# A change to a kernel

A Trainium2 kernel in Tile for eight cores. Each change is traced through the code before it is run; then its result is given, and at the end why.

## The inputs

From the reference program:

~~~python
D_MODEL = 2048
BATCH = 1
SEQ = 256
DEPTH = 2
GRID_W = 64
CTX_LEN = 256
HEAD_DIM = 128
BLOCK = 128
ROPE_THETA = 10000.0
EPS = 1e-6
NEG_INF = -1e30
A_HEADS = 8
A_KV_HEADS = 2
A_GROUP = A_HEADS // A_KV_HEADS
WINDOW = 128
A_WIDTH = A_HEADS * HEAD_DIM
A_KV = A_KV_HEADS * HEAD_DIM
B_WIDTH = 1024
HYENA_ORDER = 2
HYENA_BANDS = 16
HYENA_EMB = 1 + 2 * HYENA_BANDS
HYENA_HID = 64
SHORT_CONV = 3
DECAY_TARGET = 1e-2
DECAY_MAX = abs(math.log(DECAY_TARGET)) / 0.3
DECAY_MIN = abs(math.log(DECAY_TARGET)) / 1.5
C_HEADS = 8
C_KV_HEADS = 2
C_GROUP = C_HEADS // C_KV_HEADS
C_WIDTH = C_HEADS * HEAD_DIM
C_KV = C_KV_HEADS * HEAD_DIM
M_HEADS = 8
Q_LORA = 512
KV_LORA = 256
NOPE_DIM = 128
ROPE_DIM = 64
V_DIM = 128
QK_DIM = NOPE_DIM + ROPE_DIM
M_WIDTH = M_HEADS * V_DIM
BRANCH = A_WIDTH + B_WIDTH
EVEN_SPLIT = (A_WIDTH, A_KV, A_KV, 3 * B_WIDTH, BRANCH)
ODD_SPLIT = (C_WIDTH, C_KV, C_KV, Q_LORA, KV_LORA, ROPE_DIM, BRANCH)
EVEN_IN = sum(EVEN_SPLIT)
~~~

The reference program's inputs, by name, type and shape, before any split over the cores:

~~~text
x: bfloat16 [1, 256, 2048]
c: bfloat16 [1, 2048]
ctx: bfloat16 [1, 256, 2048]
c_ctx: bfloat16 [2048]
ada_w: bfloat16 [2, 2048, 6144]
ada_b: bfloat16 [2, 6144]
norm_g: bfloat16 [2, 2048]
w_out: bfloat16 [2, 2048, 2048]
ev_w_in: bfloat16 [1, 2048, 6656]
ev_qn_g: bfloat16 [1, 128]
ev_kn_g: bfloat16 [1, 128]
ev_sink: bfloat16 [1, 8]
ev_conv_w: bfloat16 [1, 3, 3072]
ev_conv_b: bfloat16 [1, 3072]
hy_w1: bfloat16 [1, 33, 64]
hy_b1: bfloat16 [1, 64]
hy_f1: bfloat16 [1, 64]
hy_w2: bfloat16 [1, 64, 64]
hy_b2: bfloat16 [1, 64]
hy_f2: bfloat16 [1, 64]
hy_w3: bfloat16 [1, 64, 4096]
hy_bias: bfloat16 [1, 2, 1024]
od_w_in: bfloat16 [1, 2048, 4416]
od_qn_g: bfloat16 [1, 128]
od_kn_g: bfloat16 [1, 128]
od_cq_g: bfloat16 [1, 512]
od_ckv_g: bfloat16 [1, 256]
od_wuq: bfloat16 [1, 512, 1536]
od_wukv: bfloat16 [1, 256, 2048]
od_mq_g: bfloat16 [1, 192]
od_mk_g: bfloat16 [1, 192]
~~~

## The kernel

This version passes the check below. Parts that the changes do not touch are left out, as marked.

~~~python
import math
import numpy as np
import ml_dtypes
import concourse.bass as bass
from concourse import mybir
BF = mybir.dt.bfloat16
F32 = mybir.dt.float32
FR = mybir.dt.float32r
ALU = mybir.AluOpType
ACT = mybir.ActivationFunctionType
AX = mybir.AxisListType
CB = ("core_a", "core_b", "hbm")
G8 = [list(range(8))]
EPS = 1e-6
L = 256
def input_shard_spec():
    return {
        "w_out": (None, None, CB),
        "od_wuq": (None, None, CB),
        "od_wukv": (None, None, CB),
        "ev_sink": (None, CB),
    }
def _tables():
    t = {}
    def rope(n_rot):
        pos = np.arange(L)
        row, col = (pos // 64).astype(np.float32), (pos % 64).astype(np.float32)
        nf = n_rot // 4
        inv = (10000.0 ** (-np.arange(nf, dtype=np.float32) / nf)).astype(np.float32)
        ang = np.concatenate([row[:, None] * inv, col[:, None] * inv], -1).astype(np.float32)
        c, s = np.cos(ang).T, np.sin(ang).T
        return np.stack([np.concatenate([c, c], 0), np.concatenate([s, s], 0)], 1).astype(np.float32)
# ... lines 33 to 38 left out
    def perm(n):
        h = n // 2
        p = np.zeros((n, n), np.float32)
        for d in range(h):
            p[d, d + h] = -1.0
            p[d + h, d] = 1.0
        return p.T.copy()
# ... lines 46 to 66 left out
    deltas = np.linspace(dmax, dmin, 1024).astype(np.float32)
    dec = np.exp(-tp[:, None] * deltas[None, :])
    t["decay"] = np.ascontiguousarray(dec.reshape(2, 128, 1024).transpose(1, 0, 2)).astype(np.float32)
    q = np.arange(L)
    m = np.where(np.abs(q[:, None] - q[None, :]) <= 128, 0.0, -1e30)
# ... lines 72 to 74 left out
def kernel(tc, ins, outs):
    nc = tc.nc
    V, S, P, T, DQ = nc.vector, nc.scalar, nc.gpsimd, nc.tensor, nc.sync
    pid = nc.partition_id()
    tabs = {k: nc.inline_tensor(v, name="tab_" + k) for k, v in _tables().items()}
    ds = bass.ds
    import contextlib
    es = contextlib.ExitStack()
    with es:
# ... lines 84 to 86 left out
        def next_phase(name):
            if phase[0] is not None:
                phase[0].__exit__(None, None, None)
            phase[0] = tc.sbuf_pool(name=name, bufs=1, reuse_waits="tile") if name else None
            if name:
                phase[1] = phase[0].__enter__()
        next_phase("p1")
        accp = es.enter_context(tc.psum_pool(name="accp", bufs=4))
        up = es.enter_context(tc.psum_pool(name="up", bufs=1))
        mp = es.enter_context(tc.psum_pool(name="mp", bufs=2))
        def acc(shape=(128, 512), dt=F32):
            return accp.tile(list(shape), dt, name="acc", tag="acc")
        def misc(shape=(128, 512), dt=F32):
            return mp.tile(list(shape), dt, name="misc", tag="misc")
        def mm(out, lhsT, rhs, start, stop):
            T.matmul(out, lhsT, rhs, start=start, stop=stop)
        def warm(n):
            pw = misc()
            for i in range(n):
                mm(pw[:], wo0[0][:, 0, 0:128], wo0[0][:, 0:2, :].rearrange("p a n -> p (a n)"), True, True)
        def tmp(shape, dt, tag, bufs=None):
            return phase[1].tile(list(shape), dt, name=tag, tag=tag, bufs=bufs)
        I32 = mybir.dt.int32
        def weave(*gs):
            gs = list(gs)
            while gs:
                for g in list(gs):
                    if next(g, gs) is gs:
                        gs.remove(g)
        def rsqrt_g(dst, src, scale, n, p=128, its=2):
            if scale is None:
                x = src
            else:
                x = tmp((128, n), F32, f"rsx{n}", 2)[0:p]
                yield V.tensor_scalar(x, src, scale, EPS, op0=ALU.mult, op1=ALU.add)
            i = tmp((128, n), I32, f"rsi{n}", 2)[0:p]
            yield V.tensor_scalar(i, x.bitcast(I32), 1, None, op0=ALU.logical_shift_right)
            yield V.tensor_scalar(dst.bitcast(I32), i, -1.0, float(0x5F3759DF), op0=ALU.mult, op1=ALU.add)
            V.tensor_scalar(x, x, -0.5, None, op0=ALU.mult)
            a = tmp((128, n), F32, f"rsa{n}", 2)[0:p]
            for _ in range(its):
                yield V.tensor_tensor(a, dst, x, op=ALU.mult)
                yield V.tensor_tensor(a, a, dst, op=ALU.mult)
                yield V.scalar_tensor_tensor(dst, a, 1.5, dst, op0=ALU.add, op1=ALU.mult)
        def rsqrt(*a, **k):
            weave(rsqrt_g(*a, **k))
        def gathers(items):
            with tc.collective(replica_groups=G8, shared_outs=[d for d, _ in items], sems=len(items)) as cc:
                for i, (d, s) in enumerate(items):
                    cc.remote_dma_broadcast_einops(d, s, remote_sem=cc.sems[i], repeat="R p f -> S p R f")
                for i, (d, s) in enumerate(items):
                    cc.wait_inc(cc.sems[i], 16, acquire=[d])
        EN = mybir.EngineType
        man = tc.manual_schedule(engines={EN.SP, EN.PE, EN.DVE, EN.Activation})
        man.__enter__()
        kvh = pid // 4
        tb = pid % 4
        def after(dst, src):
            DQ.dma_start(out=dst[0:1, 0, 0:2], in_=src[0:1, 0, 0:2])
        hv = cp.tile([4, 64], BF, name="hv")
        for i, k in enumerate(("hy_b1", "hy_f1", "hy_b2", "hy_f2")):
            S.dma_start(out=hv[i:i + 1, :], in_=ins[k][:, :])
        hw2 = tmp((64, 64), BF, "hw2")
        S.dma_start(out=hw2[:], in_=ins["hy_w2"][0])
        zf = tmp((33, 256), F32, "zf")
        S.dma_start(out=zf[:], in_=tabs["zfeat"][:, :])
        hw1 = tmp((33, 64), BF, "hw1")
        S.dma_start(out=hw1[:], in_=ins["hy_w1"][0])
        xo = tmp((128, 4, 256), BF, "xo")
        for s, nm in enumerate(("x", "ctx")):
            DQ.dma_start(out=xo[:, 2 * s:2 * s + 2, :], in_=ins[nm][0].rearrange("(a p) n -> p a n", p=128)[:, :, ds(pid * 256, 256)])
        ident = cp.tile([128, 128], F32, name="ident")
        DQ.dma_start(out=ident[:], in_=tabs["ident"][:, :])
        adaw = {}
        def load_ada(l, part, hold=False):
            w = wp.tile([128, 16, 256], BF, name=f"ada{l}{part}", tag="ada", bufs=2)
            if hold:
                V.tensor_copy(w[0:1, 0, 0:4], ss[0:1, :])
            DQ.dma_start(out=w[:], in_=ins["ada_w"][l].rearrange("(k p) n -> p k n", p=128)[:, :, ds(pid * 256 + part * 2048, 256)])
            adaw[l, part] = w
        vb = cp.tile([32, 128], BF, name="vb")
        V.memset(vb[:], 0.0)
        ones_m = cp.tile([128, 128], F32, name="ones_m")
        V.memset(ones_m[:], 1.0)
        ones128 = cp.tile([128, 128], FR, name="ones128")
        V.tensor_scalar(ones128[:], ones_m[:], 1.0 / 128, None, op0=ALU.mult)
        ones1 = cp.tile([128, 128], FR, name="ones1")
        V.tensor_copy(ones1[:], ones_m[:])
        onesb = cp.tile([128, 128], BF, name="onesb")
        V.memset(onesb[:], 1.0)
        ss = cp.tile([128, 4], F32, name="ss")
# ... lines 178 to 180 left out
        identb = cp.tile([128, 128], BF, name="identb")
        crow = cp.tile([32, 128], BF, name="crow")
        P.dma_start(out=crow[0:16, :], in_=ins["c"][0].rearrange("(k p) -> k p", p=128))
        P.dma_start(out=crow[16:32, :], in_=ins["c_ctx"][:].rearrange("(k p) -> k p", p=128))
        va = cp.tile([8, 256], BF, name="va")
        P.dma_start(out=va[0:6, :], in_=ins["ada_b"].rearrange("l (t n) -> (l t) n", t=3)[:, ds(pid * 256, 256)])
        P.dma_start(out=va[6:8, :], in_=ins["norm_g"][:, ds(pid * 256, 256)])
        load_ada(0, 1)
        rows = {}
        def vrow(name, src, n, w=128):
            r = sum(x[1] for x in rows.values())
            rows[name] = (r, n)
            DQ.dma_start(out=vb[r:r + n, 0:w], in_=src)
        wev = ins["ev_w_in"][0].rearrange("(k p) n -> p k n", p=128)
        W0 = {}
        def w4(name, shape=(128, 16, 128)):
            return wp.tile(list(shape), BF, name=name, tag="w4", bufs=6)
        def load_w0(name, off, hold=None):
            w = w4("w0" + name)
            if hold is not None:
                after(w, hold)
            DQ.dma_start(out=w[:], in_=wev[:, :, ds(off, 128)])
            W0[name] = w
        HYO = 1536
        load_ada(0, 0, hold=True)
        vrow("cw", ins["ev_conv_w"].rearrange("o t (s n) -> (o t s) n", s=3)[:, ds(pid * 128, 128)], 9)
        vrow("cb", ins["ev_conv_b"].rearrange("o (s n) -> (o s) n", s=3)[:, ds(pid * 128, 128)], 3)
        vrow("hb", ins["hy_bias"][0][:, ds(pid * 128, 128)], 2)
        vrow("eq", ins["ev_qn_g"][:, :], 1)
        vrow("ek", ins["ev_kn_g"][:, :], 1)
        load_w0("z", pid * 128 + HYO + 2048)
        hw3 = tmp((64, 4, 128), BF, "hw3")
        dec = tmp((128, 2, 128), F32, "dec")
        vrow("oq", ins["od_qn_g"][:, :], 1)
        vrow("ok", ins["od_kn_g"][:, :], 1)
        vrow("cq", ins["od_cq_g"][0].rearrange("(a b) -> a b", b=128), 4)
        vrow("ckv", ins["od_ckv_g"][0].rearrange("(a b) -> a b", b=128), 2)
        vrow("mqn", ins["od_mq_g"][:, 0:128], 1)
        vrow("mkn", ins["od_mk_g"][:, 0:128], 1)
        vrow("mqr", ins["od_mq_g"][:, 128:192], 1, 64)
        vrow("mkr", ins["od_mk_g"][:, 128:192], 1, 64)
        U0 = {(c, hl): wp.tile([128, 8, 512], BF, name=f"U0{c}{hl}", tag="u0" + "abcd"[2 * c + hl]) for c in range(2) for hl in range(2)}
        wod = ins["od_w_in"][0].rearrange("(k p) n -> p k n", p=128)
        w1a = [wp.tile([128, 4, 1024], BF, name=f"w1a{i}") for i in range(2)]
        def load_w1a(i):
            if i > 1:
                w1a.append(wp.tile([128, 4, 1024], BF, name=f"w1a{i}", tag=f"ob{i - 2}"))
            DQ.dma_start(out=w1a[i][:], in_=wod[:, 4 * i:4 * i + 4, 1024:2048])
        def w0tail():
            DQ.dma_start(out=hw3[:], in_=ins["hy_w3"][0].rearrange("h (o n) -> h o n", o=4)[:, :, ds(pid * 128, 128)])
            DQ.dma_start(out=dec[:], in_=tabs["decay"][:, :, ds(pid * 128, 128)])
            W0["x2"] = w4("w0x2")
            V.tensor_copy(W0["x2"][0:1, 0, 0:2], us[1, 1][0:1, 0:2])
            DQ.dma_start(out=W0["x2"][:], in_=wev[:, :, ds(pid * 128 + HYO + 1024, 128)])
            DQ.dma_start(out=dft[:].bitcast(F32), in_=tabs["dft"][:, :, :])
            DQ.dma_start(out=idft[:].bitcast(F32), in_=tabs["idft"][:, :, :])
            load_w0("gb", pid * 128 + 5632)
            load_w0("q", pid * 128)
            load_w0("k", kvh * 128 + 1024)
            load_w0("v", kvh * 128 + 1280)
            DQ.dma_start(out=r128x[:], in_=tabs["rope128x"][:, :, ds(tb * 128, 128)])
            DQ.dma_start(out=perm[:], in_=tabs["perm128"][:, :])
            DQ.dma_start(out=r128[:], in_=tabs["rope128"][:, :, :])
            DQ.dma_start(out=sink[:], in_=ins["ev_sink"][:, :].to_broadcast([128, 1]))
            DQ.dma_start(out=mask[:], in_=tabs["mask"][:, :, :])
            load_w0("ga", pid * 128 + 4608)
            load_ada(0, 2)
            load_ada(1, 1)
            for i in (1, 0):
                R["wo0"].insert(0, w4(f"wo0{i}", (128, 8, 256)))
                DQ.dma_start(out=R["wo0"][0][:], in_=ins["w_out"][0].rearrange("(k p) n -> p k n", p=128)[:, 8 * i:8 * i + 8, :])
            load_w1a(0)
        R = {"wo0": []}
        dft = wp.tile([128, 2, 512], FR, name="dft", tag="dft")
        idft = wp.tile([128, 4, 256], FR, name="idft", tag="idft")
        r128x = cp.tile([128, 2, 128], F32, name="r128x")
        perm = cp.tile([128, 128], F32, name="perm")
        r128 = cp.tile([128, 2, 256], F32, name="r128")
        sink = cp.tile([128, 1], BF, name="sink")
        mask = cp.tile([128, 2, 256], BF, name="mask")
        def stat_gather(ssl, name):
            SG = cp.tile([128, 8, 4], F32, name="SG" + name)
            gathers([(SG[:], ssl)])
            tot = cp.tile([128, 4], F32, name="tot" + name)
            V.tensor_reduce(tot[:], SG[:].rearrange("p r i -> p i r"), axis=AX.X, op=ALU.add)
            r = cp.tile([128, 4], F32, name="rst" + name)
            rsqrt(r[:], tot[:], 1.0 / 2048, 4)
            return r
        def rows_bc(r, n=4, out=None):
            pb = out if out is not None else misc((128, 512))
            for i in range(n):
                dh = tmp((128, 128), BF, "rdh", 4)
                S.activation(dh[:], identb[:], ACT.Copy, scale=r[:, i:i + 1])
                dl = tmp((128, 128), BF, "rdl", 4)
                V.scalar_tensor_tensor(dl[:], identb[:], r[:, i:i + 1], dh[:], op0=ALU.mult, op1=ALU.subtract)
                mm(pb[:, i * 128:(i + 1) * 128], onesb[:], dh[:], True, False)
                mm(pb[:, i * 128:(i + 1) * 128], onesb[:], dl[:], False, True)
            return pb
        V.tensor_copy(identb[:], ident[:])
        pc = misc((128, 32), BF)
        T.transpose(pc[:], crow[:], identb[0:32, 0:32])
        cs = tmp((128, 32), F32, "cs")
        S.activation(cs[:], pc[:], ACT.Silu)
        scb = cp.tile([128, 2, 2, 16], BF, name="scb")
        V.tensor_copy(scb[:, 0].rearrange("p s k -> p (s k)"), cs[:])
        V.tensor_tensor(scb[:, 1].rearrange("p s k -> p (s k)"), cs[:], scb[:, 0].rearrange("p s k -> p (s k)"), op=ALU.subtract)
        xown = cp.tile([128, 2, 512], BF, name="xown")
        pxo = misc((128, 2, 512), BF)
        for c in range(2):
            for i in range(4):
                T.transpose(pxo[:, c, i * 128:(i + 1) * 128], xo[:, i, c * 128:(c + 1) * 128], identb[:])
        V.tensor_copy(xown[:], pxo[:])
        pva = misc((128, 2, 8), BF)
        for c in range(2):
            T.transpose(pva[:, c, :], va[:, c * 128:(c + 1) * 128], identb[0:8, 0:8])
        phv = misc((64, 4), BF)
        T.transpose(phv[:], hv[:], identb[0:4, 0:4])
        pa01 = acc((128, 2, 2, 2))
        for c in range(2):
            for k in range(16):
                mm(pa01[:, c], adaw[0, 1][:, k, c * 128:(c + 1) * 128], scb[:, :, :, k], k == 0, k == 15)
        adar = {}
        def ada(l, part):
            ada_post(l, part, ada_mm(l, part))
        def ada_mm(l, part, pa=None):
            pa = misc((128, 2, 2, 2)) if pa is None else pa
            for c in range(2):
                for k in range(16):
                    mm(pa[:, c], adaw[l, part][:, k, c * 128:(c + 1) * 128], scb[:, :, :, k], k == 0, k == 15)
            return pa
        def ada_post(l, part, pa):
            s = tmp((128, 2, 2), F32, "adas", 2)
            r = cp.tile([128, 2, 2], F32, name=f"adar{l}{part}")
            V.tensor_copy(s[:], pa[:, :, 1, :])
            for c in range(2):
                V.scalar_tensor_tensor(r[:, c, :], pa[:, c, 0, :], vaT[:, c, 3 * l + part:3 * l + part + 1], s[:, c, :], op0=ALU.add, op1=ALU.add)
            if part == 1:
                for c in range(2):
                    V.tensor_scalar(r[:, c, :], r[:, c, :], 1.0, vaT[:, c, 6 + l:7 + l], op0=ALU.add, op1=ALU.mult)
            adar[l, part] = r
        TWO_PI = 2 * math.pi
# ... lines 322 to 324 left out
        MAGIC = 12582912.0
        def sin_layer(ps, bi, fi):
            a = tmp((64, 256), F32, "sina")
            V.tensor_scalar(a[:], ps, hvT[:, bi:bi + 1], hvT[:, fi:fi + 1], op0=ALU.add, op1=ALU.mult)
            n = tmp((64, 256), F32, "sinn")
            V.tensor_scalar(n[:], a[:], 1.0 / TWO_PI, MAGIC, op0=ALU.mult, op1=ALU.add)
            V.tensor_scalar(n[:], n[:], MAGIC, None, op0=ALU.subtract)
            for cc_ in (C1, C2, C3):
                V.scalar_tensor_tensor(a[:], n[:], -cc_, a[:], op0=ALU.mult, op1=ALU.add)
            V.tensor_scalar(a[:], a[:], 3.1415925, -3.1415925, op0=ALU.min, op1=ALU.max)
            h = tmp((64, 256), F32, "sinh", 2)
            S.activation(h[:], a[:], ACT.Sin)
            return h
        SG = cp.tile([128, 8, 4], F32, name="SG0")
        gathers([(SG[:], ss[:])])
        vaT = cp.tile([128, 2, 8], F32, name="vaT")
        hvT = cp.tile([64, 4], F32, name="hvT")
        hw1f = tmp((33, 64), F32, "hw1f")
        V.tensor_copy(hw1f[:], hw1[:])
        hw2f = tmp((64, 64), F32, "hw2f")
        V.tensor_copy(hw2f[:], hw2[:])
        def warm0(n):
            pw = misc()
            for _ in range(n):
                mm(pw[:], xo[:, 0, 0:128], xo[:, 0:2, :].rearrange("p a n -> p (a n)"), True, True)
        p1 = misc((64, 256))
        mm(p1[:], hw1f[:], zf[:], True, True)
        warm0(1)
        pa00 = acc((128, 2, 2, 2))
        ada_mm(0, 0, pa00)
        xa = tmp((128, 2, 512), F32, "xa")
        tot = cp.tile([128, 4], F32, name="tot0")
        rst = cp.tile([128, 4], F32, name="rst0")
        def fill_x():
            yield V.tensor_copy(hvT[:], phv[:])
            yield
            yield
            yield
            yield V.tensor_copy(vaT[:], pva[:])
            yield ada_post(0, 1, pa01)
        V.tensor_reduce(tot[:], SG[:].rearrange("p r i -> p i r"), axis=AX.X, op=ALU.add)
        weave(rsqrt_g(rst[:], tot[:], 1.0 / 2048, 4), fill_x())
        prb = acc()
        rl0 = tmp((128, 4), F32, "rl0")
        rh0 = tmp((128, 4), BF, "rh0")
        V.tensor_copy(rh0[:], rst[:])
        dhl = tmp((128, 2, 4, 128), BF, "dhl0")
        for i in range(4):
            V.tensor_scalar(dhl[:, 0, i, :], identb[:], rst[:, i:i + 1], None, op0=ALU.mult)
            if i == 0:
                V.tensor_tensor(rl0[:], rst[:], rh0[:], op=ALU.subtract)
        for i in range(4):
            if i % 2 == 0:
                S.activation(dhl[:, 1, i, :], identb[:], ACT.Copy, scale=rl0[:, i:i + 1])
            else:
                V.tensor_scalar(dhl[:, 1, i, :], identb[:], rl0[:, i:i + 1], None, op0=ALU.mult)
        for h in range(2):
            mm(prb[:], onesb[:], dhl[:, h].rearrange("p i n -> p (i n)"), h == 0, h == 1)
        ada_post(0, 0, pa00)
        for c in range(2):
            for s in range(2):
                sl = slice(s * 256, s * 256 + 256)
                V.scalar_tensor_tensor(xa[:, c, sl], xown[:, c, sl], adar[0, 1][:, c, s:s + 1], prb[:, sl], op0=ALU.mult, op1=ALU.mult)
        us = {}
        for c in range(2):
            for hl in range(2):
                us[c, hl] = tmp((128, 512), BF, f"us{c}{hl}")
            for s in range(2):
                sl = slice(s * 256, s * 256 + 256)
                S.activation(us[c, 0][:, sl], xa[:, c, sl], ACT.Identity, bias=adar[0, 0][:, c, s:s + 1])
            if c == 0:
                W0["x1"] = w4("w0x1")
                V.tensor_copy(W0["x1"][0:1, 0, 0:2], us[0, 0][0:1, 0:2])
                DQ.dma_start(out=W0["x1"][:], in_=wev[:, :, ds(pid * 128 + HYO, 128)])
            for s in range(2):
                sl = slice(s * 256, s * 256 + 256)
                V.scalar_tensor_tensor(us[c, 1][:, sl], xa[:, c, sl], adar[0, 0][:, c, s:s + 1], us[c, 0][:, sl], op0=ALU.add, op1=ALU.subtract)
        gathers([(U0[c, hl][:], us[c, hl][:]) for c in range(2) for hl in range(2)])
        w0tail()
        h1 = sin_layer(p1[:], 0, 1)
        wo0 = R["wo0"]
        def utile():
            return [up.tile([128, 2, 2, 128], F32, name=f"u{i}", tag=f"u{i}") for i in range(2)]
        PIECES = [(c, hl) for c in range(2) for hl in range(2)]
        def piece(ps, nm, pi, last=3, first=0):
            c, hl = PIECES[pi]
            for R in range(8):
                mm(ps[:], W0[nm][:, 2 * R + c, :], U0[c, hl][:, R, :], pi == first and R == 0, pi == last and R == 7)
        pz, px1, px2, pgb = acc(), acc(), acc(), acc()
        piece(pz, "z", 0)
        p2 = misc((64, 256))
        mm(p2[:], hw2f[:], h1[:], True, True)
        piece(px1, "x1", 0)
        h2 = sin_layer(p2[:], 2, 3)
# ... lines 419 to 425 left out
        for c in range(2):
            ph = misc((128, 4, 128))
            for h in range(2):
                mm(ph[:], h2h[:, h, c * 128:(c + 1) * 128], hw3[:], h == 0, h == 1)
            hd = tmp((128, 2, 2, 128), F32, "hd", 2)
            V.tensor_tensor(hd[:].rearrange("p o d c -> p (o d) c"), ph[:], dec[:, c:c + 1, :].to_broadcast([128, 4, 128]), op=ALU.mult)
            if c == 0:
                V.memset(hd[0:1, :, 1, :], 0.0)
# ... lines 434 to 448 left out
        pvb = misc((128, 32), BF)
        T.transpose(pvb[:], vb[:], identb[0:32, 0:32])
        vbT = cp.tile([128, 32], F32, name="vbT")
        V.tensor_copy(vbT[:], pvb[:])
        def vec(name, i=0, n=128):
            c = rows[name][0] + i
            return vbT[0:n, c:c + 1]
        def conv3(ps, si, o=None):
            taps = [vec("cw", 3 * j + si) for j in range(3)]
            o = o if o is not None else tmp((128, 2, 256), F32, f"cv{si}")
            pv = ps[:].rearrange("p (s t) -> p s t", s=2)
            S.activation(o[:], pv, ACT.Identity, scale=taps[1], bias=vec("cb", si))
            V.scalar_tensor_tensor(o[:, :, 1:256], pv[:, :, 0:255], taps[0], o[:, :, 1:256], op0=ALU.mult, op1=ALU.add)
            V.scalar_tensor_tensor(o[:, :, 0:255], pv[:, :, 1:256], taps[2], o[:, :, 0:255], op0=ALU.mult, op1=ALU.add)
            return o
        z = conv3(pz, 2, wp.tile([128, 2, 256], F32, name="cvz", tag="oa"))
# ... lines 465 to 472 left out
        KA = cp.tile([128, 2, 2, 128], F32, name="KA")
        KB = cp.tile([128, 2, 2, 128], F32, name="KB")
        KD = cp.tile([128, 2, 2, 128], F32, name="KD")
# ... lines 476 to 482 left out
        def lc_tr(zt):
            pzt = misc((128, 2, 2, 128))
            for c in range(2):
                for s in range(2):
                    T.transpose(pzt[:, c, s, :], zt[:, s, c * 128:(c + 1) * 128], ident[:])
            zT = tmp((128, 2, 256), FR, "zT")
            S.copy(zT[:], pzt[:].rearrange("p c s n -> p c (s n)"))
            return zT
        def lc_dft(zT, order):
# ... lines 492 to 495 left out
            Y = tmp((128, 4, 2, 128), FR, "Y")
# ... lines 497 to 508 left out
        def lc_inv(Y, zt, order, xm, zname):
            py = misc((128, 2, 256))
            for s in range(2):
                for fc in range(4):
                    mm(py[:, s], Y[:, fc, s, :], idft[:, fc, :], fc == 0, fc == 3)
            zn = tmp((128, 2, 256), F32, zname)
            V.scalar_tensor_tensor(zn[:], zt[:], vec("hb", order), py[:], op0=ALU.mult, op1=ALU.add)
            V.tensor_tensor(zn[:], zn[:], xm, op=ALU.mult)
            return zn
        def tokss(ps, n, d, r_name, its=2):
            sq = tmp((128, 512), FR, "sq")
            S.activation(sq[0:d, 0:n], ps, ACT.Square)
            pss = misc((128, 4, 2))
            for i in range(n // 128):
                mm(pss[:, i, :], sq[0:d, i * 128:(i + 1) * 128], ones1[0:d, 0:2], True, True)
            r = tmp((128, 4), F32, r_name)
            rsqrt(r[:, 0:n // 128], pss[:, 0:n // 128, 0], 1.0 / d, n // 128, its=its)
            return r
        def gained(ps, g, n, d=128):
            o = tmp((128, 512), F32, "hq", 2)
            S.activation(o[0:d, 0:n], ps, ACT.Copy, scale=g)
            return o
        def headnorm(ps, g, n, d=128):
            r = tokss(ps, n, d, "hnr")
            o = gained(ps, g, n, d)
            pb = rows_bc(r, n // 128)
            V.tensor_tensor(o[0:d, 0:n], o[0:d, 0:n], pb[0:d, 0:n], op=ALU.mult)
            return o
        def rope(o, n, tab, pm, d=128):
            pr = misc((128, 512))
            mm(pr[0:d, 0:n], pm, o[0:d, 0:n], True, True)
            m = tmp((128, 256), F32, "ropem")
            V.tensor_tensor(m[0:d, 0:n], pr[0:d, 0:n], tab[:, 1, :], op=ALU.mult)
            m2 = tmp((128, 256), F32, "ropem2")
            V.tensor_tensor(m2[0:d, 0:n], o[0:d, 0:n], tab[:, 0, :], op=ALU.mult)
            V.tensor_tensor(o[0:d, 0:n], m2[0:d, 0:n], m[0:d, 0:n], op=ALU.add)
        def split(dst, src):
            S.copy(dst[0], src)
            V.tensor_tensor(dst[1], src, dst[0], op=ALU.subtract)
        def gate(ps, n=512, tag="gate"):
            th = tmp((128, n), F32, "gth")
            S.activation(th[:, 0:n], ps, ACT.Tanh, scale=0.5)
            g = tmp((128, n), F32, tag)
            V.scalar_tensor_tensor(g[:, 0:n], th[:, 0:n], 1.0, ps, op0=ALU.add, op1=ALU.mult)
            return g
# ... lines 554 to 557 left out
        Y = lc_dft(zT, 0)
# ... lines 559 to 565 left out
        Y = lc_dft(zT, 1)
# ... lines 567 to 569 left out
        V.scalar_tensor_tensor(xg[:].rearrange("p s t -> p (s t)"), x2[:].rearrange("p s t -> p (s t)"), 0.5, gb[:], op0=ALU.mult, op1=ALU.mult)
        pkk = acc((128, 128))
        pvo = acc((128, 128))
        for i, (c, hl) in enumerate(PIECES):
            for R in range(8):
                mm(pkk[:], W0["k"][:, 2 * R + c, :], U0[c, hl][:, R, ds(tb * 128, 128)], i == 0 and R == 0, i == 3 and R == 7)
        sqk = tmp((128, 128), FR, "sqk")
        S.activation(sqk[:], pkk[:], ACT.Square)
        kn = gained(pkk[:], vec("ek"), 128)
        for c in range(2):
            for R in range(8):
                mm(pvo[:], U0[c, 0][:, R, ds(tb * 128, 128)], W0["v"][:, 2 * R + c, :], c == 0 and R == 0, c == 1 and R == 7)
        kvs = tmp((128, 384), BF, "kvs")
        S.copy(kvs[:, 256:384], pvo[:])
# ... lines 584 to 586 left out
        OB = [wp.tile([128, 8, 512], BF, name=f"OB{i}", tag=f"ob{i}") for i in range(2)]
        KVG0 = wp.tile([128, 8, 384], BF, name="KVG0", tag="oa")
# ... lines 589 to 596 left out
        rsqrt(rk[:], pssk[:, 0:1], 1.0 / 128, 1)
        pq = acc()
        piece(pq, "q", 0)
        piece(pq, "q", 1)
        pa02 = ada_mm(0, 2)
        prk = rows_bc(rk, 1, out=acc())
        pa11 = ada_mm(1, 1)
        V.tensor_tensor(kn[:, 0:128], kn[:, 0:128], prk[:, 0:128], op=ALU.mult)
        ada_post(0, 2, pa02)
        ada_post(1, 1, pa11)
        piece(pq, "q", 2)
        rope(kn, 128, r128x, perm[:])
# ... lines 609 to 616 left out
        w1r = wp.tile([128, 16, 320], BF, name="w1r", tag="w1r")
        DQ.dma_start(out=w1r[:], in_=wod[:, :, 2048:2368])
        w1q = w4("w1q")
        DQ.dma_start(out=w1q[:], in_=wod[:, :, ds(pid * 128, 128)])
        wuq = wp.tile([128, 4, 192], BF, name="wuq")
        DQ.dma_start(out=wuq[:], in_=ins["od_wuq"][0].rearrange("(k p) n -> p k n", p=128))
        wukv = wp.tile([128, 2, 256], BF, name="wukv")
        DQ.dma_start(out=wukv[:], in_=ins["od_wukv"][0].rearrange("(k p) n -> p k n", p=128))
        perm64 = cp.tile([64, 64], F32, name="perm64")
        DQ.dma_start(out=perm64[:], in_=tabs["perm64"][:, :])
        r128o = cp.tile([128, 2, 32], F32, name="r128o")
        DQ.dma_start(out=r128o[:], in_=tabs["rope128"][:, :, ds(pid * 32, 32)])
        r64o = cp.tile([64, 2, 32], F32, name="r64o")
        DQ.dma_start(out=r64o[:], in_=tabs["rope64"][:, :, ds(pid * 32, 32)])
        r64 = cp.tile([64, 2, 256], F32, name="r64")
        DQ.dma_start(out=r64[:], in_=tabs["rope64"][:, :, :])
        piece(pq, "q", 3)
        qsc = cp.tile([128, 4], F32, name="qsc")
# ... lines 635 to 638 left out
        nsk = cp.tile([128, 2], F32, name="nsk")
# ... lines 640 to 643 left out
        S.activation(sqq[:], pq[:], ACT.Square)
        pga = acc()
        def pga0(r0, r1):
            for R in range(r0, r1):
                mm(pga[:], W0["ga"][:, 2 * R, :], U0[0, 0][:, R, :], R == 0, False)
# ... lines 649 to 654 left out
        for h in range(2):
            V.tensor_copy(khl[:, h, :].rearrange("p (r t) -> p r t", r=4), KVG0[:, ds(kvh * 4, 4), h * 128:(h + 1) * 128])
        V.tensor_tensor(qhl[:, 1, :], qn[:], qhl[:, 0, :], op=ALU.subtract)
        P.tensor_copy(v0[:], KVG0[:, ds(kvh * 4, 4), 256:384])
        pssq = misc((128, 4, 2))
        for i in range(4):
# ... lines 661 to 664 left out
        PASS = ((0, 0), (0, 1), (1, 0))
        def sm_max(ps, nk, nr, snk=None):
            m = tmp((128, 1), F32, "sm_m", 4)
            V.tensor_reduce(m[:], ps[:, 0:nk], axis=AX.X, op=ALU.max)
            nm = tmp((128, 1), F32, "sm_nm", 4)
            if snk is not None:
                V.tensor_scalar(nm[:], m[:], nr, snk[:, 1:2], op0=ALU.mult, op1=ALU.min)
            else:
                V.tensor_scalar(nm[:], m[:], nr, None, op0=ALU.mult)
            return nm
        def sm_exp(ps, nk, nm, r, snk=None):
            e = tmp((128, 512), BF, "sm_e", 3)
            zs = tmp((128, 2), F32, "sm_z", 4)
            S.activation(e[:, 0:nk], ps[:, 0:nk], ACT.Exp, bias=nm[:], scale=r, accum_out=zs[:, 0:1])
            if snk is not None:
                S.activation(zs[:, 1:2], snk[:, 0:1], ACT.Exp, bias=nm[:])
            return e, zs
        def sm_diag(zs, snk=None):
            if snk is not None:
                V.tensor_tensor(zs[:, 0:1], zs[:, 0:1], zs[:, 1:2], op=ALU.add)
            rz = tmp((128, 1), F32, "sm_rz", 4)
            V.reciprocal(rz[:], zs[:, 0:1])
            dg = tmp((128, 128), BF, "sm_dg", 4)
            V.tensor_scalar(dg[:], identb[:], rz[:], 0.5, op0=ALU.mult, op1=ALU.mult)
            return dg
        def softmax(ps, nk, nr, r, snk=None):
            e, zs = sm_exp(ps, nk, sm_max(ps, nk, nr, snk), r, snk)
            return e, sm_diag(zs, snk)
        def av(e, dg, nk, oT, q0, vch):
            pp = misc((128, 512))
            n = nk // 128
            for c in range(n):
                mm(pp[:, c * 128:(c + 1) * 128], e[:, c * 128:(c + 1) * 128], dg[:], True, True)
            pT = tmp((128, 512), BF, "sm_pT", 2)
            V.tensor_copy(pT[:, 0:nk], pp[:, 0:nk])
            for c in range(n):
                mm(oT[:, q0:q0 + 128], vch(c), pT[:, c * 128:(c + 1) * 128], c == 0, c == n - 1)
        nrq0 = tmp((128, 4), F32, "nrq0")
        V.tensor_scalar(nrq0[:], rq0[:, 0:4], -1.0, None, op0=ALU.mult)
        def score0(qt):
            lat = qt < 2
            nk, k0 = (512, 0) if lat else (256, 256)
            ps = up.tile([128, 512], F32, name="ps", tag=f"u{qt % 2}") if qt != 2 else acc()
            for n_, (a, b) in enumerate(PASS):
                mm(ps[:, 0:nk], qhl[:, a, qt * 128:(qt + 1) * 128], khl[:, b, k0:512], n_ == 0, n_ == 2 and not lat)
            if lat:
                mm(ps[:, 0:256], identb[:], mask[:, qt, :], False, True)
            return ps
        NK0 = (512, 512, 256, 256)
        def max0(ps, qt):
            return sm_max(ps, NK0[qt], nrq0[:, qt:qt + 1], nsk)
        def exp0(ps, nm, qt):
            return sm_exp(ps, NK0[qt], nm, rq0[:, qt:qt + 1], nsk)
        def av0(e, dg, qt):
            av(e, dg, NK0[qt], po, qt * 128, (lambda c: v0[:, c, :]) if qt < 2 else (lambda c: v0[:, 2 + c, :]))
        pys = [acc((128, 2, 256)), acc((128, 2, 256))]
        def wout0(c, ob_, w, first, last, ss_=(0, 1), t0=0):
            for R in range(8):
                for s in ss_:
                    mm(pys[s][:, c, :], w[:, R, c * 128:(c + 1) * 128], ob_[:, R, s * 256 - t0:s * 256 - t0 + 256], first and c == 0 and R == 0, last and c == 1 and R == 7)
        def pT0_of(qt):
            e, zs = ez[qt]
            n = NK0[qt] // 128
            pp = misc((128, 512))
            for c in range(n):
                mm(pp[:, c * 128:(c + 1) * 128], e[:, c * 128:(c + 1) * 128], dgs[qt][:], True, True)
            pT = tmp((128, 512), BF, "sm_pT", 2)
            (S.copy if qt % 2 else V.tensor_copy)(pT[:, 0:n * 128], pp[:, 0:n * 128])
            return pT
        def av0(pT, qt):
            n, c0 = NK0[qt] // 128, 0 if qt < 2 else 2
            for c in range(n):
                mm(po[qt // 2][:, qt % 2 * 128:qt % 2 * 128 + 128], v0[:, c0 + c, :], pT[:, c * 128:(c + 1) * 128], c == 0, c == n - 1)
        nms, ez, dgs, pTs = [], [], [], []
        sp = [score0(qt) for qt in range(3)]
        piece(pga, "ga", 2, 2)
        po = [None, acc()]
        nms.append(max0(sp[0], 0))
        ez.append(exp0(sp[0], nms[0], 0))
# ... lines 744 to 749 left out
        gA = cp.tile([128, 2, 2], F32, name="gA")
        xA = wp.tile([128, 2, 512], F32, name="xA", tag="u0b")
# ... lines 752 to 760 left out
        po[0] = up.tile([128, 256], F32, name="po0", tag="u0")
# ... lines 762 to 767 left out
        OA = [wp.tile([128, 8, 256], BF, name=f"OA{s}", tag="oa" if s == 0 else "idft") for s in range(2)]
        B1 = cp.tile([128, 8, 2, 4], BF, name="B1")
# ... lines 770 to 795 left out
        w1a.append(wp.tile([128, 4, 1024], BF, name="w1a2", tag="ob0"))
        V.tensor_copy(w1a[2][0:1, 0, 0:2], oa[1][0:1, 0:2])
        DQ.dma_start(out=w1a[2][:], in_=wod[:, 8:12, 1024:2048])
# ... lines 799 to 801 left out
        def load_w1g(h):
            DQ.dma_start(out=w1g[h][:], in_=wod[:, :, ds(pid * 128 + 2368 + 1024 * h, 128)])
        wo1 = [w4(f"wo1{i}", (128, 8, 256)) for i in range(2)]
        def load_wo1(i):
            DQ.dma_start(out=wo1[i][:], in_=ins["w_out"][1].rearrange("(k p) n -> p k n", p=128)[:, 8 * i:8 * i + 8, :])
        pbias = up.tile([128, 14, 4], F32, name="pbias", tag="u0")
        V.memset(pbias[64:128, 2, :], 0.0)
        next_phase("p3")
        def w1col(k, off, w):
            return w1a[k // 4][:, k % 4, off:off + w] if off < 1024 else w1r[:, k, off - 1024:off - 1024 + w]
        TOFF = [(1024, 128), (1152, 128), (512, 128), (640, 128), (768, 128), (896, 128), (0, 128), (128, 128), (1280, 64), (256, 128), (384, 128)]
        def bias_mm(ps, wk, w):
            for k in range(16):
                mm(ps, wk(k), B1[:, k // 2, k % 2, :], k == 0, k == 15)
        hs = wp.tile([128, 2, 512], F32, name="hs", tag="ada", bufs=2)
        sq1 = wp.tile([128, 2, 512], FR, name="sq1", tag="idft")
        ha = wp.tile([128, 2, 512], F32, name="ha", tag="ada", bufs=2)
        ut = wp.tile([128, 8, 2, 2, 2, 32], BF, name="ut", tag="u0d")
        ul = [tmp((128, 2, 256), BF, f"ul{i}") for i in range(2)]
        Utok = wp.tile([128, 8, 256], BF, name="Utok", tag="dft")
        UG = [wp.tile([128, 8, 512], BF, name=f"UG{i}", tag="u0" + "ca"[i]) for i in range(2)]
        SG1 = cp.tile([128, 8, 4], F32, name="SG1")
        Bg = cp.tile([128, 8, 4], F32, name="Bg")
        ss1 = cp.tile([128, 4], F32, name="ss1")
        cctx = tc.collective(replica_groups=G8, shared_outs=[Utok[:], SG1[:], UG[0][:], UG[1][:], Bg[:]], sems=5)
        cc = cctx.__enter__()
        SL = [slice(0, 256), slice(256, 512)]
# ... lines 829 to 846 left out
        for k in range(16):
            mm(pbias[:, 3, :], w1a[k // 4][:, k % 4, ds(pid * 128, 128)], B1[:, k // 2, k % 2, :], False, k == 15)
        warm(4)
        bown = tmp((128, 4, 4), F32, "bown")
# ... lines 851 to 875 left out
        UT = Utok[:].rearrange("p r (c h x) -> p r c h x", c=2, h=2)
        def tproj(ps, ti, n=64, hl=2):
            off, w = TOFF[ti]
            for h in range(hl):
                for k in range(16):
                    mm(ps, w1col(k, off, w), UT[:, k // 2, k % 2, h, 0:n], h == 0 and k == 0, h == hl - 1 and k == 15)
        pmkv, pmq = acc((128, 2, 64)), acc((128, 4, 32))
        for a in range(2):
            tproj(pmkv[:, a, :], a)
        tot1 = cp.tile([128, 4], F32, name="tot1")
        V.tensor_reduce(tot1[:], SG1[:].rearrange("p r i -> p i r"), axis=AX.X, op=ALU.add)
        rst1 = cp.tile([128, 4], F32, name="rst1")
# ... lines 888 to 893 left out
        for q_ in range(2):
            V.tensor_tensor(down[:, q_, :], ident[:, ds(tb * 32, 32)], rst1[:, ds(2 * q_ + kvh, 1)].to_broadcast([128, 32]), op=ALU.mult)
        pown = up.tile([128, 2, 32], F32, name="pown", tag="u1")
        mm(pown[:], ones_m[:], down[:], True, True)
# ... lines 898 to 900 left out
        for c in range(2):
            DQ.dma_start(out=ada12[c][:], in_=ins["ada_w"][1].rearrange("(k p) n -> p k n", p=128)[:, :, ds(pid * 256 + 4096 + c * 128, 128)])
        def bc_f32(pb, r, n, p=128, w=128):
            for i in range(n):
                d = tmp((128, 128), F32, "bcd", 4)
                if i % 2 == 0:
                    S.activation(d[0:p, 0:w], ident[0:p, 0:w], ACT.Copy, scale=r[:, i:i + 1])
                else:
                    V.tensor_scalar(d[0:p, 0:w], ident[0:p, 0:w], r[:, i:i + 1], None, op0=ALU.mult)
                mm(pb[:, i * w:(i + 1) * w], ones_m[0:p, :], d[0:p, 0:w], True, True)
            return pb
        for a in range(2, 4):
            tproj(pmq[:, a, :], 2 + a, 32)
        def scaled(*a, **k):
            out = []
            for _ in scaled_g(out, *a, **k):
                pass
            return out[0]
        def scaled_g(out, ps, ti, na, p=128, lat=False, tag="t"):
            n = 32 if lat else 64
            t = tmp((128, na, n), F32, tag)
            out.append(t)
            r = rown[0:p, 0, :] if lat else rown[0:p].rearrange("p s t -> p (s t)")
            yield V.tensor_tensor(t[0:p], ps, r.unsqueeze(1).to_broadcast([p, na, n]), op=ALU.mult)
            if lat:
                yield V.tensor_tensor(t[0:p], t[0:p], bias[0:p, ti:ti + na, 0:1].to_broadcast([p, na, n]), op=ALU.add)
            else:
                tv = t[0:p].rearrange("p a (s t) -> p a s t", s=2)
                yield V.tensor_tensor(tv, tv, bias[0:p, ti:ti + na, :].unsqueeze(3).to_broadcast([p, na, 2, 32]), op=ALU.add)
        def sqr(t, p, na, n, tag):
            q = tmp((128, na, n), FR, tag)
            S.activation(q[0:p], t[0:p], ACT.Square)
            return q
        def colsum(ps, q, p, idx, n):
            for j, a in enumerate(idx):
                mm(ps, q[0:p, a, 0:n], ones1[0:p, 0:2], j == 0, j == len(idx) - 1)
# ... lines 937 to 939 left out
        qmq = sqr(tmq, 128, 4, 32, "qmq")
        pk1 = acc((128, 2, 64))
        tproj(pk1[:, 0, :], 6)
        tmkvg = tmp((128, 2, 64), F32, "tmkvg")
# ... lines 944 to 949 left out
        tproj(pk1[:, 1, :], 7)
        pmr = acc((128, 64))
        tproj(pmr[0:64, :], 8)
        xa_ = tmp((64, 2), F32, "xa_")
# ... lines 954 to 958 left out
        def fill_k():
            for _ in range(4):
                yield
            yield from scaled_g(otk, pk1[:], 0, 2, tag="tk")
# ... lines 963 to 976 left out
        pmv = up.tile([128, 2, 64], F32, name="pmv", tag="u1")
# ... lines 978 to 983 left out
        KVa = wp.tile([128, 8, 512], BF, name="KVa", tag="u0b")
        KVb = wp.tile([128, 8, 512], BF, name="KVb", tag="u0d")
# ... lines 986 to 994 left out
        def fill_a():
            yield V.tensor_tensor(mkv_v[:, :, 1, :], tmkv[:], mkv_v[:, :, 0, :], op=ALU.subtract)
            yield V.tensor_tensor(mq_v[:, :, 1, :], tmq[:], mq_v[:, :, 0, :], op=ALU.subtract)
            cc.remote_dma_broadcast_einops(KVa[:], KSa[:], remote_sem=cc.sems[0], repeat="R p f -> S p R f")
            V.tensor_copy(w1g[0][0:1, 0, 0:2], KSa[0:1, 0:2])
            load_w1g(0)
            tv_ = tmp((128, 2, 64), F32, "tv")
            yield V.tensor_tensor(tv_[:], pmv[:], rown[:].rearrange("p s t -> p (s t)").unsqueeze(1).to_broadcast([128, 2, 64]), op=ALU.mult)
            yield
            yield V.tensor_tensor(vs_v[:].rearrange("p a (s t) -> p a s t", s=2), tv_[:].rearrange("p a (s t) -> p a s t", s=2), bias[:, 2:4, :].unsqueeze(3).to_broadcast([128, 2, 2, 32]), op=ALU.add)
        weave(rsqrt_g(rbb[:], xb_[:], None, 3, p=64), fill_a())
        ugr = lambda k, h: UG[h][:, k // 2, (k % 2) * 256:(k % 2) * 256 + 256]
        pq1 = acc()
        bias_mm(pq1[:, 256:260], lambda k: w1q[:, k, :], 128)
        nq = [0]
        def q1mm(n):
            for k in range(nq[0], nq[0] + n):
                mm(pq1[:, 0:256], w1q[:, k % 16, :], ugr(k % 16, k // 16), k == 0, k == 31)
            nq[0] += n
        q1mm(8)
        pa12 = acc((128, 2, 2, 2))
        for c in range(2):
            for k in range(16):
# ... lines 1018 to 1028 left out
        rb1 = up.tile([128, 512], F32, name="rb1", tag="u1")
# ... lines 1030 to 1052 left out
        def mqg(a, h):
            o = 256 + 64 * a + 32 * h
            return KVa[:, :, o:o + 32]
        def mkvg(a, h):
            o = 128 * a + 64 * h
            return KVa[:, :, o:o + 64]
        def krg(h):
            return KVb[0:64, :, 384 + 64 * h:448 + 64 * h]
        pg1 = [None, None]
        def gproj(h, k0, k1_):
            if k0 == 0:
                pg1[h] = acc()
                bias_mm(pg1[h][:, 256:260], lambda k: w1g[h][:, k, :], 128)
            for k in range(k0, k1_):
                mm(pg1[h][:, 0:256], w1g[h][:, k, :], ugr(k, 0), k == 0, k == 15)
        ada_post(1, 2, pa12)
        gd = tmp((128, 2, 128), F32, "rdiag", 1)
        for c in range(2):
# ... lines 1071 to 1076 left out
        V.tensor_scalar(tq[:], tq[:], gb1[:, 2, 1:2], None, op0=ALU.add)
        pkn = acc()
        for a in range(2):
            for h in range(2):
                mm(pkn[:], wukv[:, a, 0:128], mkvg(a, h), a == 0 and h == 0, a == 1 and h == 1)
        pqn = up.tile([128, 512], F32, name="pqn", tag="u0")
# ... lines 1083 to 1085 left out
        pqr = up.tile([128, 512], F32, name="pqr", tag="u1")
# ... lines 1087 to 1119 left out
        k1 = wp.tile([128, 2, 8, 64], BF, name="k1", tag="ob0")
        KG = KVb[:, :, 0:256].rearrange("p r (a f) -> p r a f", a=2)
        P.tensor_copy(k1[:].rearrange("p h r t -> p r h t"), KG[:, :, ds(kvh, 1), :].rearrange("p r o (h t) -> p r (o h) t", h=2))
        v1T = tmp((128, 8, 64), BF, "v1T")
        VG = KVb[:, :, 256:384].rearrange("p r (a t) -> p r a t", a=2)
        P.tensor_copy(v1T[:], VG[:, :, ds(kvh, 1), :].rearrange("p r o t -> p r (o t)"))
        mkvh = wp.tile([128, 2, 512], BF, name="mkvh", tag="ob1")
        for a in range(2):
# ... lines 1128 to 1139 left out
        kmn = wp.tile([128, 512], F32, name="kmn", tag="w1a0")
# ... lines 1141 to 1146 left out
        def ggate(h):
            V.tensor_copy(gb1[:, h, 0:1], pg1[h][:, 258:259])
            t = tmp((128, 256), F32, "tg", 2)
            yield V.tensor_tensor(t[:], pg1[h][:, 0:256], rbS[:, 0:256], op=ALU.mult)
            V.tensor_tensor(gb1[:, h, 1:2], pg1[h][:, 256:257], gb1[:, h, 0:1], op=ALU.add)
            V.tensor_scalar(gb1[:, h, 0:1], gb1[:, h, 1:2], 0.5, None, op0=ALU.mult)
            yield
            th = tmp((128, 256), F32, "gth2", 2)
            yield S.activation(th[:], t[:], ACT.Tanh, scale=0.5, bias=gb1[:, h, 0:1])
            V.tensor_scalar(t[:], t[:], gb1[:, h, 1:2], None, op0=ALU.add)
            g1[h] = tmp((128, 256), F32, f"gate1{h}")
            yield V.scalar_tensor_tensor(g1[h][:], th[:], 1.0, t[:], op0=ALU.add, op1=ALU.mult)
        def score_c(qt):
            qs = slice(qt * 128, (qt + 1) * 128)
            ps = acc()
            for n_, (a, b) in enumerate(PASS):
                mm(ps[:], q1hl[:, a, qs], k1[:, b].rearrange("p r t -> p (r t)"), n_ == 0, n_ == 2)
            return ps
        def fill_q():
            yield V.tensor_tensor(q1hl[:, 1, :], q1[:, 0:256], q1hl[:, 0, :], op=ALU.subtract)
            m3 = tmp((128, 256), F32, "ropem2")
            yield V.tensor_tensor(m3[0:64], qmr[:], r64[:, 0, :], op=ALU.mult)
            m4 = tmp((128, 256), F32, "ropem")
            yield V.tensor_tensor(m4[0:64], prr[0:64, 0:256], r64[:, 1, :], op=ALU.mult)
            yield V.tensor_tensor(qmr[:], m3[0:64], m4[0:64], op=ALU.add)
            yield V.scalar_tensor_tensor(qmnhl[:, 1, :], pqn[:, 0:256], qsc[:, 2:3], qmnhl[:, 0, :], op0=ALU.mult, op1=ALU.subtract)
# ... lines 1173 to 1181 left out
        def score_m(qt):
            qs = slice(qt * 128, (qt + 1) * 128)
            ps = up.tile([128, 512], F32, name="psm", tag=f"u{qt}")
            for n_, (a, b) in enumerate(PASS):
                mm(ps[:], qmnhl[:, a, qs], kmnhl[:, b, :], n_ == 0, False)
            for n_, (a, b) in enumerate(PASS):
                mm(ps[:], qmrhl[:, a, qs], krg(b), False, n_ == 2)
            return ps
        def pT_of(e, dg, on_act):
            pp = misc((128, 512))
            for c in range(4):
                mm(pp[:, c * 128:(c + 1) * 128], e[:, c * 128:(c + 1) * 128], dg[:], True, True)
            pT = tmp((128, 512), BF, "sm_pT", 2)
            (S.copy if on_act else V.tensor_copy)(pT[:], pp[:])
            return pT
        def av1(pT, oT, q0, v):
            for c in range(4):
                mm(oT[:, q0:q0 + 128], v[:, c, :], pT[:, c * 128:(c + 1) * 128], c == 0, c == 3)
        pvm = acc((128, 4, 128))
        for c in range(4):
            for a in range(2):
                mm(pvm[:, c, :], mkvh[:, a, c * 128:(c + 1) * 128], wukv[:, a, 128:256], a == 0, a == 1)
        h1r = wp.tile([128, 2, 256], F32, name="h1r", tag="w1a1")
# ... lines 1205 to 1208 left out
        pkb = bc_f32(up.tile([128, 512], F32, name="pkb", tag="u0"), rmm[:, 0:4], 4)
        pqb = bc_f32(up.tile([128, 512], F32, name="pqb", tag="u1"), rr[:], 2)
# ... lines 1211 to 1213 left out
        for c in range(4):
            T.transpose(pvv[:, c, :], v1T[:, 2 * c:2 * c + 2, :].rearrange("p r t -> p (r t)"), identb[:])
        sc.append(score_c(1))
        V.tensor_tensor(kmn[:], kmn[:], pkb[:], op=ALU.mult)
# ... lines 1218 to 1248 left out
        gproj(1, 4, 8)
        po1 = [acc(), acc()]
        av1(pT, po1[0], 0, v1)
        gproj(1, 8, 16)
        av1(pT2, po1[1], 0, v1)
        o1 = {(h, i): tmp((128, 128), BF, f"o1{h}{i}") for h in range(2) for i in range(2)}
        OG = {(h, i): wp.tile([128, 8, 128], BF, name=f"OG{h}{i}", tag=("oa", "w1a0", "idft", "w1r")[2 * h + i]) for h in range(2) for i in range(2)}
        cctx = tc.collective(replica_groups=G8, shared_outs=[t[:] for t in OG.values()], sems=4)
        cc = cctx.__enter__()
        def send_o(h, i, po):
            V.tensor_tensor(o1[h, i][:], po[:, 0:128], g1[h][:, i * 128:(i + 1) * 128], op=ALU.mult)
            cc.remote_dma_broadcast_einops(OG[h, i][:], o1[h, i][:], remote_sem=cc.sems[2 * h + i], repeat="R p f -> S p R f")
# ... lines 1261 to 1269 left out
        for _ in g1_:
            pass
        po2 = [acc(), acc()]
        av1(pT, po2[0], 0, vm)
        av1(pT2, po2[1], 0, vm)
# ... lines 1275 to 1290 left out
        FO = [wp.tile([128, 8, 256], BF, name=f"FO{a}", tag="u0" + "ca"[a]) for a in range(2)]
# ... lines 1292 to 1297 left out
~~~

## The check

Each version is built for the chip and then run in the instruction-level simulator with its race detector on. The run must end, and the outputs must be finite and agree with the reference within bounds. A version can fail by a data race, a semaphore race, a deadlock, NaN or inf, wrong values, a read of memory that it has not written, or a refusal by the build. The simulator fills memory that was never written with NaN and refuses most reads of bytes that still belong to an earlier tile. Tile gives a tile its slot at its first write; tiles of one tag take their slots in the order in which the code first writes them, while other ready work may be reordered; a deadlock over slots is found when the kernel is built.

## Change 1, to the kernel above

~~~diff
--- before.py
+++ after.py
@@ -210,7 +210,9 @@
         vrow("ek", ins["ev_kn_g"][:, :], 1)
         load_w0("z", pid * 128 + HYO + 2048)
         hw3 = tmp((64, 4, 128), BF, "hw3")
+        DQ.dma_start(out=hw3[:], in_=ins["hy_w3"][0].rearrange("h (o n) -> h o n", o=4)[:, :, ds(pid * 128, 128)])
         dec = tmp((128, 2, 128), F32, "dec")
+        DQ.dma_start(out=dec[:], in_=tabs["decay"][:, :, ds(pid * 128, 128)])
         vrow("oq", ins["od_qn_g"][:, :], 1)
         vrow("ok", ins["od_kn_g"][:, :], 1)
         vrow("cq", ins["od_cq_g"][0].rearrange("(a b) -> a b", b=128), 4)
@@ -227,8 +229,6 @@
                 w1a.append(wp.tile([128, 4, 1024], BF, name=f"w1a{i}", tag=f"ob{i - 2}"))
             DQ.dma_start(out=w1a[i][:], in_=wod[:, 4 * i:4 * i + 4, 1024:2048])
         def w0tail():
-            DQ.dma_start(out=hw3[:], in_=ins["hy_w3"][0].rearrange("h (o n) -> h o n", o=4)[:, :, ds(pid * 128, 128)])
-            DQ.dma_start(out=dec[:], in_=tabs["decay"][:, :, ds(pid * 128, 128)])
             W0["x2"] = w4("w0x2")
             V.tensor_copy(W0["x2"][0:1, 0, 0:2], us[1, 1][0:1, 0:2])
             DQ.dma_start(out=W0["x2"][:], in_=wev[:, :, ds(pid * 128 + HYO + 1024, 128)])
@@ -340,9 +340,7 @@
         vaT = cp.tile([128, 2, 8], F32, name="vaT")
         hvT = cp.tile([64, 4], F32, name="hvT")
         hw1f = tmp((33, 64), F32, "hw1f")
-        V.tensor_copy(hw1f[:], hw1[:])
         hw2f = tmp((64, 64), F32, "hw2f")
-        V.tensor_copy(hw2f[:], hw2[:])
         def warm0(n):
             pw = misc()
             for _ in range(n):
@@ -350,16 +348,15 @@
         p1 = misc((64, 256))
         mm(p1[:], hw1f[:], zf[:], True, True)
         warm0(1)
-        pa00 = acc((128, 2, 2, 2))
-        ada_mm(0, 0, pa00)
         xa = tmp((128, 2, 512), F32, "xa")
         tot = cp.tile([128, 4], F32, name="tot0")
         rst = cp.tile([128, 4], F32, name="rst0")
         def fill_x():
-            yield V.tensor_copy(hvT[:], phv[:])
             yield
             yield
-            yield
+            yield V.tensor_copy(hw1f[:], hw1[:])
+            yield V.tensor_copy(hvT[:], phv[:])
+            yield V.tensor_copy(hw2f[:], hw2[:])
             yield V.tensor_copy(vaT[:], pva[:])
             yield ada_post(0, 1, pa01)
         V.tensor_reduce(tot[:], SG[:].rearrange("p r i -> p i r"), axis=AX.X, op=ALU.add)
@@ -380,8 +377,11 @@
                 V.tensor_scalar(dhl[:, 1, i, :], identb[:], rl0[:, i:i + 1], None, op0=ALU.mult)
         for h in range(2):
             mm(prb[:], onesb[:], dhl[:, h].rearrange("p i n -> p (i n)"), h == 0, h == 1)
-        ada_post(0, 0, pa00)
-        for c in range(2):
+        pa00 = acc((128, 2, 2, 2))
+        ada_mm(0, 0, pa00)
+        for c in range(2):
+            if c:
+                ada_post(0, 0, pa00)
             for s in range(2):
                 sl = slice(s * 256, s * 256 + 256)
                 V.scalar_tensor_tensor(xa[:, c, sl], xown[:, c, sl], adar[0, 1][:, c, s:s + 1], prb[:, sl], op0=ALU.mult, op1=ALU.mult)
~~~

### Trace

1. Hunks in order.
- Hunk 1 adds DMAs into `hw3` and `dec` on `DQ` right after their `tmp` calls.
- Hunk 2 drops the same two DMAs from `w0tail`.
- Hunk 3 removes the copies into `hw1f` and `hw2f` after their `tmp` calls.
- Hunk 4 removes the early `pa00 = acc(...)` and `ada_mm(0, 0, pa00)`, and re-spaces `fill_x`, which now holds the copies into `hw1f`, `hvT`, `hw2f` and `vaT`, in that order.
- Hunk 5 places `pa00` and `ada_mm` after the `prb` matmuls, and `ada_post(0, 0, pa00)` inside the xa loop at `c == 1`.

2. Do `hw3` and `dec` have other tenants or an early reader? Each has its own tag in pool p1. Shapes are [64,4,128] and [128,2,128], the same as the old DMAs. Their readers, `mm(ph[:], h2h..., hw3[:], ...)` and the `hd` product with `dec`, come much later in the code, so they pick up a dependency on the DMA. Sources are an input and a table, and both exist by then. `vrow` DMAs on either side touch only `vb`. These two hunks are clean.

3. Is `hw2f` written before it is read? Its reader is `mm(p2[:], hw2f[:], h1[:], True, True)`, after the gathers of `us`. The weave that drains `fill_x` runs before `prb`. The write precedes the read, and `V.tensor_copy(hw2f[:], hw2[:])` closes it.

4. Is `hw1f` written before it is read? The code order after the change is:
- `hw1f = tmp((33, 64), F32, "hw1f")`, which writes nothing;
- `mm(p1[:], hw1f[:], zf[:], True, True)`, a read of 33 partitions by 64 fp32;
- `warm0(1)`, then the definition of `fill_x`, whose body does not run at that point;
- `weave(rsqrt_g(...), fill_x())`, which on trip 3 of `fill_x` traces `V.tensor_copy(hw1f[:], hw1[:])`.

A generator emits only when `next` is called, so the copy is traced after the matmul. No other printed line writes `hw1f`. At the matmul the access history of `hw1f` is empty: there is no write to depend on, and no slot, because a slot comes with the first write. Dependencies follow code order, so the later copy is a write after this read and cannot serve as its producer.

5. Could a PSUM slot wait put the matmul behind the copy by chance? `misc` has two buffers. Its sequence is `pc`, `pxo`, `pva`, `phv`, `p1`. `pva` and `phv` hold both slots until `vaT` and `hvT` are copied. Both of those copies follow the `hw1f` copy on DVE. So `p1` can take a bank only after a DVE instruction that stands behind the `hw1f` copy, and that copy must, as a write after read, stand behind the matmul. That is a circle rather than a rescue. In the old text `hvT` was the first yield and depended on nothing of PE's, so `p1` got its bank. The circle is met only if the build first accepts a read of a tile with no write and no slot; the read is the earlier event, at tracing.

6. Does moving `pa00` disturb the `acc` ring of four? First writes are now `pa01`, `prb`, `pa00`, then `pz`, `px1`, `px2`, `pgb`. `pz` takes the fourth slot; `px1`, `px2` and `pgb` take banks of tiles whose readers (`ada_post(0,1)`, the xa loop, `ada_post(0,0)`) are already in the code above. `prb` and `pa00` have separate banks, so DVE reads of `prb` while PE fills `pa00` meet no shared bank; the Trainium skill's PSUM page makes that the condition for safe concurrency. Nothing is wrong here.

7. Is `adar[0, 0]` ready for its users? `ada_post(0, 0, pa00)` runs at `c == 1` of the xa loop. The xa statements read only `adar[0, 1]`, written by `yield ada_post(0, 1, pa01)` in the weave, after `vaT`. The `us` loop, which reads `adar[0, 0]`, is a later loop. The order holds. `adas` has two buffers and two uses, which fit.

8. Does `hvT` still precede `sin_layer(p1[:], 0, 1)`? It is copied in the weave, and the call is after `w0tail()`. Yes.

9. Weighing: one fault stands, the matmul for `p1` reading `hw1f` ahead of its only write, on every schedule. The circle of step 5 follows from the same misplaced line and is second, since it requires the read to be admitted. The forecast is a read of memory never written, with a slot deadlock at build as the nearest alternative.

Verdict before the run: it reads memory that it has not written, or goes out of bounds (chance of passing: 3 in 100).

### Result

The version deadlocked.

~~~text
concourse.bass_interp.DeadlockException: Deadlock detected!
Tile misc_267 (needed by I-268, InstMatmult from kernel.py::102) is waiting for a slot of tag 'misc' (without tag= or offset=, a tile's tag is its name) of pool 'mp' (bufs=2); all of that tag's slots are held by misc_219, misc_222.
If the tiles on a line above must be live at the same time, raise bufs= for their tag or give some of them another tag.
Core 0, ins I-270, InstMatmult from kernel.py::102 deadlocked waiting for instruction I-268, InstMatmult from kernel.py::102 to start in instruction I-270
Core 0, ins I-280, InstTensorCopy from kernel.py::357 deadlocked waiting for instruction I-268, InstMatmult from kernel.py::102 to complete in instruction I-280
Core 0, ins I-281, InstTensorScalarPtr from kernel.py::125 deadlocked waiting for instruction I-280, InstTensorCopy from kernel.py::357 to start in instruction I-281
Core 0, ins I-283, InstTensorTensor from kernel.py::128 deadlocked waiting for instruction I-281, InstTensorScalarPtr from kernel.py::125 to complete in instruction I-283
Core 0, ins I-284, InstTensorCopy from kernel.py::358 deadlocked waiting for instruction I-283, InstTensorTensor from kernel.py::128 to start in instruction I-284
Core 0, ins I-285, InstTensorTensor from kernel.py::129 deadlocked waiting for instruction I-283, InstTensorTensor from kernel.py::128 to complete in instruction I-285
Core 0, ins I-285, InstTensorTensor from kernel.py::129 deadlocked waiting for instruction I-284, InstTensorCopy from kernel.py::358 to start in instruction I-285
Core 0, ins I-286, InstTensorCopy from kernel.py::359 deadlocked waiting for instruction I-285, InstTensorTensor from kernel.py::129 to start in instruction I-286
Core 0, ins I-287, InstTensorScalarPtr from kernel.py::130 deadlocked waiting for instruction I-285, InstTensorTensor from kernel.py::129 to complete in instruction I-287
Core 0, ins I-287, InstTensorScalarPtr from kernel.py::130 deadlocked
~~~

## Trying a fix

Step 5 found this circle, and step 4 its root. `misc_267` is `p1`, I-268 its matmul; `misc_219` and `misc_222` are `pva` and `phv`. I-280 copies `hw1f` and waits for I-268; I-284 copies `hvT`. The matmul must be traced after the weave.

~~~diff
--- before.py
+++ after.py
@@ -346,7 +346,4 @@
             for _ in range(n):
                 mm(pw[:], xo[:, 0, 0:128], xo[:, 0:2, :].rearrange("p a n -> p (a n)"), True, True)
-        p1 = misc((64, 256))
-        mm(p1[:], hw1f[:], zf[:], True, True)
-        warm0(1)
         xa = tmp((128, 2, 512), F32, "xa")
         tot = cp.tile([128, 4], F32, name="tot0")
@@ -362,4 +359,7 @@
         V.tensor_reduce(tot[:], SG[:].rearrange("p r i -> p i r"), axis=AX.X, op=ALU.add)
         weave(rsqrt_g(rst[:], tot[:], 1.0 / 2048, 4), fill_x())
+        p1 = misc((64, 256))
+        mm(p1[:], hw1f[:], zf[:], True, True)
+        warm0(1)
         prb = acc()
         rl0 = tmp((128, 4), F32, "rl0")
~~~

The `hw1f` copy now precedes its reader, and the copies of `hvT` and `vaT`, which free both `misc` slots, wait for neither `p1` nor the warm-up tile. PE then runs `p1`, the warm-up, `prb` and `pa00`; the DVE work before them needs none of these. `p2` can take the warm-up tile's slot. Space totals do not change. The remaining risk is a fault in the moved `pa00` or the early DMAs, and it looks small. Chance of passing: 93 in 100.

The patched version passed the check.

The run confirms that tracing the three moved lines after the weave cures the fault; the patched version was not run on a chip. The patch keeps every move of the change, and PE still runs `p1`, the warm-up and `prb` in that order. "must be traced after the weave" is too strong: in the kernel that passed before the change the matmul stood before the weave, with the `hw1f` copy ahead of it. Moving `warm0(1)` was not tested alone.

## Why change 1 failed

The deciding rule is the check's: Tile gives a tile its slot at its first write, and a deadlock over slots is found when the kernel is built. The message shows two more waits that close the circle, a copy behind an earlier read of its target and DVE instructions behind one another. Before the change the `hw1f` copy stood ahead of the matmul, so the `hvT` copy could free a slot.

On a chip. The build stops while the instructions are being ordered, so no program exists and nothing reaches a chip.

The trace in hindsight. Step 5 had the result in hand: it counted `pc`, `pxo`, `pva`, `phv`, `p1` on two buffers, and found that "both of those copies follow the `hw1f` copy on DVE". It then demoted this with "met only if the build first accepts a read of a tile with no write and no slot; the read is the earlier event, at tracing". That refusal at tracing was assumed, and step 9 ranked by it. The message shows that the build accepted the read and made the later copy wait for it. Step 5 also says that the old `hvT` copy "depended on nothing of PE's"; it reads `phv`, which a PE transpose writes. What it did not wait for was the `p1` matmul.

The check's text would have pointed the other way: it leaves memory that was never written to the simulator, which fills it with NaN, while "a deadlock over slots is found when the kernel is built". The build comes first, so a closed circle at build precedes any fault in the run.

Step 4 correctly found the read ahead of its only write. It did not show that this fault would be met first. The patched version has neither the early read nor the circle.

To carry over. When a write is moved behind an instruction that reads its target, list which pool slots that reader waits for and whether their releases stand behind the moved write, by engine order or through any chain of waits. A circle found there stops the build before any unwritten read can be simulated.
